# A change to a kernel

A Trainium2 kernel in Tile. Each change is traced through the code before it is run; then its result is given, and at the end why.

## The inputs

From the reference program:

~~~python
D_MODEL = 1024
BATCH = 1
SEQ = 256
DEPTH = 2
CHUNK = 64
Q_BLOCK = 128
N_BRANCH = 3
BRANCH_W = D_MODEL
EPS = 1e-6
FOX_HD = 64
FOX_HEADS = BRANCH_W // FOX_HD
SSM_HD = 64
SSM_HEADS = BRANCH_W // SSM_HD
SSM_W = SSM_HEADS * SSM_HD
SSM_GROUPS = 4
SSM_STATE = 128
SSM_CONV_K = 4
SSM_CONV_DIM = SSM_W + 2 * SSM_GROUPS * SSM_STATE
DIFF_HD = 64
DIFF_HEADS = BRANCH_W // (2 * DIFF_HD)
DIFF_QK_W = DIFF_HEADS * 2 * DIFF_HD
DIFF_V_W = DIFF_HEADS * 2 * DIFF_HD
ROPE_THETA = 500000.0
ROT_DIM = DIFF_HD // 4
SPLIT_SIZES = (
    BRANCH_W, BRANCH_W, BRANCH_W, FOX_HEADS, BRANCH_W,
    SSM_W, SSM_CONV_DIM, SSM_HEADS,
    DIFF_QK_W, DIFF_QK_W, DIFF_V_W, DIFF_V_W,
    N_BRANCH * D_MODEL,
)
N_IN = sum(SPLIT_SIZES)
kernel_name = 'hybrid_fox_ssd_diffattn_streaming'
_drawn_inputs = setup_inputs
def setup_inputs(seed: int = 0) -> dict:
    key = jax.random.key(seed)
    ks = jax.random.split(key, 16)
    f32 = jnp.float32
    x = jax.random.normal(ks[0], (BATCH, SEQ, D_MODEL), f32)
    norm_w = 1.0 + 0.02 * jax.random.normal(ks[1], (DEPTH, D_MODEL), f32)
    w_in = jax.random.normal(ks[2], (DEPTH, D_MODEL, N_IN), f32) * D_MODEL ** -0.5
    b_forget = jax.random.uniform(ks[3], (DEPTH, FOX_HEADS), f32, minval=1.0, maxval=4.0)
    conv_w = jax.random.normal(ks[4], (DEPTH, SSM_CONV_K, SSM_CONV_DIM), f32) * SSM_CONV_K ** -0.5
    conv_b = 0.01 * jax.random.normal(ks[5], (DEPTH, SSM_CONV_DIM), f32)
    dt0 = jnp.exp(jax.random.uniform(ks[6], (DEPTH, SSM_HEADS), f32,
                                     minval=math.log(1e-3), maxval=math.log(1e-1)))
    dt_bias = dt0 + jnp.log(-jnp.expm1(-dt0))
    a_log = jnp.log(jax.random.uniform(ks[7], (DEPTH, SSM_HEADS), f32, minval=1.0, maxval=16.0))
    d_skip = 1.0 + 0.02 * jax.random.normal(ks[8], (DEPTH, SSM_HEADS), f32)
    ssm_norm_w = 1.0 + 0.02 * jax.random.normal(ks[9], (DEPTH, SSM_W), f32)
    diff_lambda = 0.1 * jax.random.normal(ks[10], (DEPTH, 4, DIFF_HD), f32)
    subln_w = 1.0 + 0.02 * jax.random.normal(ks[11], (DEPTH, 2 * DIFF_HD), f32)
    w_branch = jax.random.normal(ks[12], (DEPTH, N_BRANCH, BRANCH_W, D_MODEL), f32) * BRANCH_W ** -0.5
    w_out = jax.random.normal(ks[13], (DEPTH, D_MODEL, D_MODEL), f32) * D_MODEL ** -0.5
    final_norm_w = 1.0 + 0.02 * jax.random.normal(ks[14], (D_MODEL,), f32)
    return {'x': x, 'norm_w': norm_w, 'w_in': w_in, 'b_forget': b_forget, 'conv_w': conv_w,
            'conv_b': conv_b, 'dt_bias': dt_bias, 'a_log': a_log, 'd_skip': d_skip,
            'ssm_norm_w': ssm_norm_w, 'diff_lambda': diff_lambda, 'subln_w': subln_w,
            'w_branch': w_branch, 'w_out': w_out, 'final_norm_w': final_norm_w}
def setup_inputs(seed=0):
    import zlib
    import numpy as np
    out = dict(_drawn_inputs(seed))
    spreads = {}
    factors = {'conv_b': 5.626,
     'd_skip': 6.725,
     'ssm_norm_w': 4.139,
     'diff_lambda': 4.025,
     'subln_w': 8.0,
     'final_norm_w': 2.873}
    for name, (base, spread) in spreads.items():
        noise = np.random.default_rng([zlib.crc32(name.encode()), seed]).standard_normal(out[name].shape)
        drawn = base * np.exp(spread * noise) if base else spread * noise
        out[name] = jnp.asarray(drawn.astype(out[name].dtype))
    for name, factor in factors.items():
        out[name] = (out[name] * factor).astype(out[name].dtype)
    return out
~~~

## The kernel

This version passes the check below.

~~~python
import math
from contextlib import ExitStack
import numpy as np
import concourse.bass as bass
import concourse.tile as tile
from concourse import mybir
from concourse.masks import make_identity
from concourse._compat import with_exitstack
F32 = mybir.dt.float32
F32R = mybir.dt.float32r
AF = mybir.ActivationFunctionType
ALU = mybir.AluOpType
AX = mybir.AxisListType
P = 128
D = 1024
T = 256
DEPTH = 2
EPS = 1e-6
NEG = -1.0e30
BIG = 3.0e38
KT = D // P
UNITS = 4
KU = KT // UNITS
FQ, FK, FV, FF, FG = 0, 1024, 2048, 3072, 3088
SZ, SX, SB, SC, SDT = 4112, 5136, 6160, 6672, 7184
DQ, DK, DV, DG, MG = 7200, 8224, 9248, 10272, 11296
BUDGET = 3.0
URGENT = 3000
WARM = 24
BEHIND = 1
ACTSQ = (2, 4)
def rope_tables():
    pos = np.arange(T, dtype=np.float32)
    inv = np.float32(500000.0) ** (-np.arange(0, 16, 2, dtype=np.float32) / np.float32(16))
    ang = (pos[:, None] * inv[None, :]).astype(np.float32)
    c, s = np.cos(ang).T, np.sin(ang).T
    cos = np.tile(np.concatenate([c, c]), (8, 1))
    sin = np.tile(np.concatenate([-s, s]), (8, 1))
    return np.ascontiguousarray(np.stack([cos, sin], axis=1).astype(np.float32))
def chunk_list():
    names = []
    names += [("fv0", [("w", FV, 512)]), ("fv1", [("w", FV + 512, 272)]),
              ("fv2", [("w", FV + 784, 240), ("w", FF, 16), ("w", SDT, 16)])]
    col = dict(fq0=FQ, fk0=FK, fg0=FG, fq1=FQ + 512, fk1=FK + 512, fg1=FG + 512,
               sB=SB, sC=SC, sx0=SX, sx1=SX + 512, sz0=SZ, sz1=SZ + 512,
               dq0=DQ, dk0=DK, dv0=DV, dv1=DV + 512, dq1=DQ + 512, dk1=DK + 512, dg0=DG, dg1=DG + 512)
    col.update({f"mg{n}{c}": MG + n * D + 512 * c for n in range(3) for c in range(2)})
    order = ["fq0", "fk0", "fg0", "fq1", "fk1", "fg1", "sB", "sC", "sx0", "sx1", "mg00", "mg01", "wb00", "wb01",
             "sz0", "sz1", "dq0", "dk0", "dv0", "dv1", "dq1", "dk1", "dg0", "dg1",
             "mg10", "mg11", "wb10", "wb11", "mg20", "mg21", "wb20", "wb21", "wo0", "wo1"]
    for k in order:
        if k in col:
            names.append((k, [("w", col[k], 512)]))
        elif k[:2] == "wb":
            names.append((k, [("b" + k[2], 512 * int(k[3]), 512)]))
        else:
            names.append((k, [("o", 512 * int(k[2]), 512)]))
    out, off = [], 0
    for l in range(DEPTH):
        for k, parts in names:
            n = sum(p[2] for p in parts)
            out.append((l, k, parts, off, n))
            off += D * n
    return out, off
def pack_weights(w_in, w_branch, w_out):
    chunks, total = chunk_list()
    flat = np.empty(total, w_in.dtype)
    for l, k, parts, off, n in chunks:
        src = []
        for t, c, m in parts:
            a = w_in[l] if t == "w" else w_out[l] if t == "o" else w_branch[l, int(t[1])]
            src.append(a[:, c:c + m])
        a = np.concatenate(src, axis=1) if len(src) > 1 else src[0]
        flat[off:off + D * n] = a.reshape(UNITS, KU, P, n).transpose(0, 2, 1, 3).reshape(-1)
    return flat
def pack_small(conv_w, conv_b, ssm_norm_w, subln_w):
    rows = np.concatenate([conv_w.reshape(DEPTH, 64, P), conv_b.reshape(DEPTH, 16, P),
                           ssm_norm_w.reshape(DEPTH, 8, P), subln_w.reshape(DEPTH, 1, P)], axis=1)
    return np.ascontiguousarray(rows.transpose(0, 2, 1))
@with_exitstack
def trunk(ctx: ExitStack, tc: tile.TileContext, x, norm_w, weights, small, vectors,
          final_norm_w, rope_t, out):
    nc = tc.nc
    V, S, G, PE = nc.vector, nc.scalar, nc.gpsimd, nc.tensor
    const = ctx.enter_context(tc.tile_pool(name="const", bufs=1))
    wraw = ctx.enter_context(tc.tile_pool(name="wraw", bufs=4))
    wsp = ctx.enter_context(tc.tile_pool(name="wsp", bufs=8))
    ap = ctx.enter_context(tc.tile_pool(name="ap", bufs=41))
    sp = ctx.enter_context(tc.tile_pool(name="sp", bufs=5))
    tp = ctx.enter_context(tc.tile_pool(name="tp", bufs=2))
    sm = ctx.enter_context(tc.tile_pool(name="sm", bufs=2))
    dr = ctx.enter_context(tc.tile_pool(name="dr", bufs=1, space=bass.MemoryType.DRAM))
    pp = ctx.enter_context(tc.tile_pool(name="pp", bufs=3, space=bass.MemoryType.PSUM))
    pq = ctx.enter_context(tc.tile_pool(name="pq", bufs=3, space=bass.MemoryType.PSUM))
    pt = ctx.enter_context(tc.tile_pool(name="pt", bufs=2, space=bass.MemoryType.PSUM))
    SMALL = nc.sync
    def a2(shape=None, dtype=F32):
        return ap.tile(shape or [P, 2, 256], dtype, name="a2")
    def rows():
        return [a2([P, 512]) for _ in range(2)]
    def halves():
        return tuple([a2(dtype=F32R) for _ in range(4)] for _ in range(2))
    def at(half, kt):
        return half[kt // 2][:, kt % 2, :]
    def bank(pool, name):
        return pool.tile([P, 512], F32, name=name)
    ident = const.tile([P, P], F32, name="ident")
    upper = const.tile([P, P], F32, name="upper")
    ones = const.tile([P, P], F32, name="ones")
    bmask = const.tile([P, 384], F32, name="bmask")
    mhalf = const.tile([P, 8], F32, name="mhalf")
    rot = const.tile([P, 2, T], F32, name="rot")
    def constants():
        make_identity(nc, ident)
        G.memset(ones, 1.0)
        G.memset(upper, 1.0)
        G.affine_select(out=upper, in_=upper, pattern=[[1, P]], compare_op=ALU.is_ge,
                        fill=0.0, base=0, channel_multiplier=-1)
        G.memset(bmask, 0.0)
        G.memset(bmask[0:64, 64:P], NEG)
        G.memset(bmask[0:64, 320:384], NEG)
        G.memset(mhalf, -0.5)
    par = [dict() for _ in range(DEPTH)]
    def load_params(l):
        d = par[l]
        lam_init = 0.8 - 0.6 * math.exp(-0.3 * l)
        pT = const.tile([P, 89], F32, name=f"pT{l}")
        nc.sync.dma_start(pT, small[l])
        br = const.tile([P, 320], F32, name=f"br{l}")
        nc.sync.dma_start(br, vectors[l].partition_broadcast(P))
        V.tensor_scalar(out=pT[:, 0:80], in0=pT[:, 0:80], scalar1=0.5, scalar2=None, op0=ALU.mult)
        V.tensor_scalar(out=pT[:, 88:89], in0=pT[:, 88:89], scalar1=0.5 * (1.0 - lam_init),
                        scalar2=None, op0=ALU.mult)
        d["conv"] = lambda j, k: pT[:, k * 16 + j:k * 16 + j + 1]
        d["convb"] = lambda j: pT[:, 64 + j:65 + j]
        d["snw"] = lambda j: pT[:, 80 + j:81 + j]
        d["subln"] = pT[:, 88:89]
        d["bias"] = br[:, 0:32]
        S.activation(out=br[:, 32:48], in_=br[:, 32:48], func=AF.Exp)
        d["ea"] = br[:, 32:48]
        d["dskip"] = br[:, 48:64]
        lv = br[:, 64:320].rearrange("p (a d) -> p a d", d=64)
        ls = const.tile([P, 2], F32, name=f"ls{l}")
        V.tensor_tensor(out=lv[:, 0::2, :], in0=lv[:, 0::2, :], in1=lv[:, 1::2, :], op=ALU.mult)
        V.tensor_reduce(out=ls, in_=lv[:, 0::2, :], axis=AX.X, op=ALU.add)
        S.activation(out=ls, in_=ls, func=AF.Exp)
        nlam = const.tile([P, 1], F32, name=f"nlam{l}")
        V.tensor_tensor(out=nlam, in0=ls[:, 1:2], in1=ls[:, 0:1], op=ALU.subtract)
        V.tensor_scalar(out=nlam, in0=nlam, scalar1=-lam_init, scalar2=None, op0=ALU.add)
        d["nlam"] = nlam
    def rstd_of(ss, n, eps, width):
        r = sm.tile([P, 8], F32, name="rstd")
        V.tensor_scalar(out=r[:, 0:width], in0=ss, scalar1=1.0 / n, scalar2=eps,
                        op0=ALU.mult, op1=ALU.add)
        G.tensor_tensor(out=r[:, 0:width], in0=r[:, 0:width], in1=mhalf[:, 0:width], op=ALU.pow)
        return r
    def split_bank(ps, hi, lo, scale=None):
        if scale is None:
            return (S.copy(out=hi, in_=ps),
                    V.tensor_tensor(out=lo, in0=ps, in1=hi.bitcast(F32), op=ALU.subtract))
        else:
            S.activation(out=hi, in_=ps, func=AF.Copy, scale=scale)
            V.scalar_tensor_tensor(out=lo, in0=ps, scalar=scale, in1=hi.bitcast(F32),
                                   op0=ALU.mult, op1=ALU.subtract)
    def split_rows(src, hi, lo, tt, c):
        ps = bank(pt, "pt")
        for j in range(4):
            PE.transpose(ps[:, j * P:(j + 1) * P], src[:, j * P:(j + 1) * P], ident)
        ts = slice(tt * P, (tt + 1) * P)
        p4 = ps.rearrange("p (i j t) -> p i j t", i=2, t=P)
        for i in range(2):
            last = split_bank(p4[:, i], hi[2 * c + i][:, :, ts], lo[2 * c + i][:, :, ts])
        return last
    def norm_scale(ss):
        V.tensor_reduce(out=ss[:, 0:1], in_=ss, axis=AX.X, op=ALU.add)
        return rstd_of(ss[:, 0:1], D, EPS, 1)
    def norm_apply(xt, xs, r, wb, c):
        V.scalar_tensor_tensor(out=xs[c], in0=xt[c], scalar=r[:, 0:1], in1=wb[c],
                               op0=ALU.mult, op1=ALU.mult)
    chunks, _ = chunk_list()
    def load_chunk(off, total, after=None, behind=()):
        units = []
        for u in range(UNITS):
            raw = wraw.tile([P, KU * 512], F32, name="raw")[:, 0:KU * total]
            o = off + u * KU * P * total
            ins = nc.sync.dma_start(raw, weights[o:o + KU * P * total].rearrange("(p f) -> p f", p=P)).ins
            if u == BEHIND:
                for late in behind:
                    tc.add_manual_dep(late, ins.name, mybir.DependencyInfo(
                        mybir.DependencyClass.NoSync, mybir.DependencyReason.DATA), reason="order")
            hi = wsp.tile([P, KU * 512], F32R, name="whi")[:, 0:KU * total]
            lo = wsp.tile([P, KU * 512], F32R, name="wlo")[:, 0:KU * total]
            with ExitStack() as es:
                if u > 0 and after:
                    for ins in after:
                        es.enter_context(tc.issue_after(ins))
                S.copy(out=hi, in_=raw)
                V.tensor_tensor(out=lo, in0=raw, in1=hi.bitcast(F32), op=ALU.subtract)
            units.append(tuple(t.rearrange("p (k n) -> p k n", k=KU) for t in (hi, lo)))
        return units, total
    ORDER = [(u, k, i) for u in range(UNITS) for k in range(KU) for i in range(3)]
    EARLY = [(u, k, i) for u, i in ((0, 0), (0, 1), (0, 2), (1, 0), (1, 2), (1, 1),
                                    (2, 0), (2, 2), (2, 1), (3, 0), (3, 2), (3, 1)) for k in range(KU)]
    def bform(ch, act, tt, order=ORDER):
        units, n = ch
        ahi, alo = act
        ps = bank(pp, "pp")
        for u, k, i in order:
            whi, wlo = units[u]
            kt = u * KU + k
            ts = slice(tt * P, (tt + 1) * P)
            a, w = ((ahi, whi), (ahi, wlo), (alo, whi))[i]
            PE.matmul(ps[:, 0:n], lhsT=at(a, kt)[:, ts], rhs=w[:, k, 0:n],
                      start=((u, k, i) == order[0]), stop=((u, k, i) == order[-1]))
        return ps
    def aform(ch, act, jj):
        units, n = ch
        ahi, alo = act
        ps = bank(pp, "pp")
        for u in range(UNITS):
            whi, wlo = units[u]
            for k in range(KU):
                kt = u * KU + k
                for j in range(2):
                    c0 = (2 * jj + j) * P
                    for i, (w, a) in enumerate(((whi, ahi), (whi, alo), (wlo, ahi))):
                        PE.matmul(ps[:, j * T:(j + 1) * T], lhsT=w[:, k, c0:c0 + P], rhs=at(a, kt),
                                  start=(kt == 0 and j == 0 and i == 0), stop=(kt == KT - 1 and j == 1 and i == 2))
        return ps
    scr_x = dr.tile([2, P, D], F32, name="scr_x")
    L = [dict() for _ in range(DEPTH)]
    def make_h(l, tt, xt, xs, ss, gap):
        st = L[l]
        if tt == 0:
            st["hT"] = halves()
        with tc.high_priority(URGENT):
            r = norm_scale(ss)
            for c in range(2):
                norm_apply(xt, xs, r, st["nwb"], c)
        yield gap
        with tc.high_priority(URGENT):
            for c in range(2):
                st["split"] = split_rows(xs[c], st["hT"][0], st["hT"][1], tt, c)
        st[f"h{tt}"] = True
    def load_nwb(l):
        L[l]["nwb"] = spread(norm_w[l])
    def spread(vec):
        tiles = rows()
        for c in range(2):
            nc.sync.dma_start(tiles[c], vec[512 * c:512 * c + 512].partition_broadcast(P))
        return tiles
    jobs = []
    slot = [0]
    def start_job(gen, *args):
        jobs.append([gen(*args), slot[0]])
    def pump(budget):
        slot[0] += 1
        i = 0
        while i < len(jobs):
            gen, ready = jobs[i]
            if ready > slot[0]:
                i += 1
                continue
            if budget <= 0 and not (len(jobs[i]) > 2):
                i += 1
                continue
            try:
                r = next(gen)
            except StopIteration:
                jobs.pop(i)
                continue
            if r == "wait":
                pass
            else:
                gap, cost = r if isinstance(r, tuple) else (r, 0.0)
                jobs[i][1] = slot[0] + gap
                budget -= cost
            i += 1
        return budget
    def need(l, *names):
        while any(k not in L[l] for k in names):
            yield "wait"
    def small_chain(l, ps_by_tt):
        st, pr = L[l], par[l]
        v = sm.tile([P, 2, 32], F32, name="sc_v", bufs=1)
        for tt in range(2):
            V.tensor_tensor(out=v[:, tt, :], in0=ps_by_tt[tt], in1=pr["bias"], op=ALU.add)
        V.tensor_scalar(out=v[:, :, 0:16], in0=v[:, :, 0:16], scalar1=-1.0, scalar2=None, op0=ALU.mult)
        m = sm.tile([P, 2, 32], F32, name="sc_m", bufs=1)
        V.scalar_tensor_tensor(out=m, in0=v, scalar=-1.0, in1=v, op0=ALU.mult, op1=ALU.min)
        S.activation(out=m, in_=m, func=AF.Exp)
        s = sm.tile([P, 2, 32], F32, name="sc_s", bufs=1)
        V.tensor_scalar(out=s, in0=m, scalar1=2.0, scalar2=None, op0=ALU.add)
        V.reciprocal(out=s, in_=s)
        V.tensor_tensor(out=s, in0=s, in1=m, op=ALU.mult)
        q = sm.tile([P, 2, 32], F32, name="sc_q", bufs=1)
        V.tensor_tensor(out=q, in0=s, in1=s, op=ALU.mult)
        p = sm.tile([P, 2, 32], F32, name="sc_p", bufs=1)
        V.tensor_scalar(out=p, in0=q, scalar1=2.0 / 15, scalar2=None, op0=ALU.mult)
        for c in (13, 11, 9, 7, 5, 3):
            V.scalar_tensor_tensor(out=p, in0=p, scalar=2.0 / c, in1=q, op0=ALU.add, op1=ALU.mult)
        V.scalar_tensor_tensor(out=p, in0=p, scalar=2.0, in1=s, op0=ALU.add, op1=ALU.mult)
        lm = sm.tile([P, 2, 32], F32, name="sc_l")
        V.scalar_tensor_tensor(out=lm, in0=v, scalar=0.0, in1=p, op0=ALU.max, op1=ALU.add)
        dt = sm.tile([P, 2, 16], F32, name="sc_dt")
        V.tensor_copy(dt, lm[:, :, 16:32])
        for tt in range(2):
            V.scalar_tensor_tensor(out=lm[:, tt, 16:32], in0=lm[:, tt, 16:32], scalar=-1.0,
                                   in1=pr["ea"], op0=ALU.mult, op1=ALU.mult)
        yield 2, 1.5
        ps = bank(pq, "pq")
        for tt in range(2):
            PE.matmul(ps[:, tt * 16:(tt + 1) * 16], lhsT=upper, rhs=lm[:, tt, 16:32],
                      start=True, stop=True)
        acs = sm.tile([P, 2, 16], F32, name="sc_acs")
        V.tensor_copy(acs, ps[:, 0:32].rearrange("p (t h) -> p t h", h=16))
        pf = bank(pq, "pq")
        PE.matmul(pf[0:32, 0:P], lhsT=lm[:, 0, :], rhs=upper, start=True, stop=True)
        PE.matmul(pf[0:32, P:T], lhsT=lm[:, 1, :], rhs=upper, start=True, stop=False)
        PE.matmul(pf[0:16, P:T], lhsT=lm[:, 0, 0:16], rhs=ones, start=False, stop=True)
        cum = sm.tile([32, T], F32, name="sc_cum", bufs=1)
        V.tensor_copy(cum, pf[0:32, 0:T])
        V.tensor_scalar(out=cum[0:16], in0=cum[0:16], scalar1=8.0, scalar2=None, op0=ALU.mult)
        scr = dr.tile([32, T], F32, name=f"scr{l}")
        SMALL.dma_start(scr, cum)
        st.update(dt=dt, acs=acs, scr=scr)
    SPANS = ((0, slice(0, P)), (1, slice(P, 384)))
    def scores(st, pre, b, sc, bias, nm, rs, held):
        j, q, k = b % 2, st[f"{pre}q{b // 2}"], st[f"{pre}k{b // 2}"]
        ps = [bank(pq, "pq") for _ in range(2)]
        for o, qs, n in ((0, slice(0, P), P), (P, slice(P, T), T)):
            for i in range(2):
                r = slice(64 * i, 64 * i + 64)
                mm = PE.matmul(ps[i][:, o:o + n], lhsT=q[r, j, qs], rhs=k[r, j, 0:n], start=True, stop=True)
                if o + i == 0:
                    tc.add_manual_dep(mm.ins, held.name, mybir.DependencyInfo(
                        mybir.DependencyClass.Sync, mybir.DependencyReason.DATA), reason="place for the scores")
        for i in range(2):
            for t, sl in SPANS:
                V.tensor_tensor_reduce(out=sc[:, i, sl], in0=ps[i][:, sl], in1=bias(i)[:, sl], scale=-0.125,
                                       scalar=BIG, op0=ALU.add, op1=ALU.min, accum_out=nm[:, i, t:t + 1])
            for t, sl in SPANS:
                S.activation(out=sc[:, i, sl], in_=sc[:, i, sl], func=AF.Exp, scale=-1.0,
                             bias=nm[:, i, t:t + 1], accum_out=rs[:, i, t:t + 1])
    def fox(l):
        st = L[l]
        yhi, ylo = halves()
        st["_yA"] = [(yhi, ylo), 0]
        for b in range(8):
            start_job(fox_pair, l, b, yhi, ylo)
    def fox_pair(l, b, yhi, ylo):
        st = L[l]
        hb, j = b // 2, b % 2
        yield from need(l, "scr")
        sc = sp.tile([P, 2, 384], F32, name="sc")
        rows = st["scr"][2 * b:2 * b + 2, :]
        SMALL.dma_start(sc[:, :, 0:P], rows[:, 0:P].partition_broadcast(P))
        SMALL.dma_start(sc[:, :, P:384], rows.partition_broadcast(P))
        for i in (0, 2):
            v = sc[:, :, i * P:(i + 1) * P]
            held = G.affine_select(out=v, in_=v, pattern=[[0, 2], [-1, P]], compare_op=ALU.is_ge,
                                   fill=NEG, base=0, channel_multiplier=1).ins
        yield 1, 0.0
        yield from need(l, f"fq{hb}", f"fk{hb}")
        nm = sm.tile([P, 2, 2], F32, name="nm")
        rs = sm.tile([P, 2, 2], F32, name="rs")
        scores(st, "f", b, sc, lambda i: sc[:, i, :], nm, rs, held)
        ri = sm.tile([P, 2, 2], F32, name="ri")
        V.reciprocal(out=ri, in_=rs)
        V.tensor_scalar(out=ri, in0=ri, scalar1=0.5, scalar2=None, op0=ALU.mult)
        for i in range(2):
            for t, sl in SPANS:
                V.tensor_scalar(out=sc[:, i, sl], in0=sc[:, i, sl], scalar1=ri[:, i, t:t + 1],
                                scalar2=None, op0=ALU.mult)
        yield 2, 2.2
        yield from need(l, "fv", f"fg{hb}")
        pTs = []
        for i in range(2):
            ps = bank(pq, "pq")
            for t in range(3):
                PE.transpose(ps[:, t * P:(t + 1) * P], sc[:, i, t * P:(t + 1) * P], ident)
            pT = tp.tile([P, 384], F32, name="pT", bufs=3)
            done = S.copy(out=pT, in_=ps[:, 0:384]).ins
            pTs.append(pT)
        yield 1, 0.0
        po = bank(pt, "pt")
        with tc.high_priority(URGENT):
            for t, o, n in ((0, 0, T), (1, P, P)):
                for i in range(2):
                    h = 2 * b + i
                    mm = PE.matmul(po[64 * i:64 * i + 64, o:T],
                                   lhsT=st["fv"][t][h // 8][:, h % 8 * 64:(h % 8 + 1) * 64],
                                   rhs=pTs[i][:, t * T:t * T + n], start=(t == 0), stop=(t == 1))
                    if t + i == 0:
                        tc.add_manual_dep(mm.ins, done.name, mybir.DependencyInfo(
                            mybir.DependencyClass.Sync, mybir.DependencyReason.DATA), reason="both heads")
        yt = sc[:, 0, 0:T]
        V.tensor_tensor(out=yt, in0=po[:, 0:T], in1=st[f"fg{hb}"][:, j, :], op=ALU.mult)
        S.copy(out=at(yhi, b), in_=yt)
        V.tensor_tensor(out=at(ylo, b), in0=yt, in1=at(yhi, b).bitcast(F32), op=ALU.subtract)
        st["_yA"][1] += 1
        if st["_yA"][1] == 8:
            st["yA"] = st["_yA"][0]
        yield 1, 0.75
    def conv_tile(l, u, xc, j):
        pr = par[l]
        S.activation(out=xc, in_=u, func=AF.Identity, scale=pr["conv"](j, 3), bias=pr["convb"](j))
        for k in (2, 1, 0):
            s = 3 - k
            V.scalar_tensor_tensor(out=xc[:, s:T], in0=u[:, 0:T - s], scalar=pr["conv"](j, k),
                                   in1=xc[:, s:T], op0=ALU.mult, op1=ALU.add)
    def ssd(l):
        st = L[l]
        st["_s"] = dict(n=0)
        start_job(ssd_cb, l)
        for c in range(2):
            for tt in range(2):
                start_job(ssd_x, l, c, tt)
        for g in range(4):
            start_job(ssd_group, l, g)
        for tt in range(2):
            start_job(ssd_norm, l, tt)
    def ssd_cb(l):
        st = L[l]
        yield from need(l, "sB", "sC")
        yield 1
        bT, cT = st["sB"], st["sC"]
        cb = []
        for gp in range(2):
            ps = bank(pq, "pq")
            for i in range(2):
                for b in range(2):
                    o = (2 * i + b) * P
                    PE.matmul(ps[:, o:o + P], lhsT=bT[gp][:, i, b * P:(b + 1) * P],
                              rhs=cT[gp][:, i, b * P:(b + 1) * P], start=True, stop=True)
            m = sm.tile([P, 4, P], F32, name="cb")
            V.tensor_tensor(out=m, in0=ps.rearrange("p (a b) -> p a b", b=P),
                            in1=upper.unsqueeze(1).broadcast_to([P, 4, P]), op=ALU.mult)
            cb.append(m)
        ps = bank(pt, "pt")
        for g in range(4):
            PE.transpose(ps[:, g * P:(g + 1) * P], bT[g // 2][:, g % 2, 0:P], ident)
        btok = sm.tile([P, 512], F32, name="btok", bufs=1)
        S.copy(out=btok, in_=ps)
        e1 = sm.tile([P, 16], F32, name="e1")
        S.activation(out=e1, in_=st["acs"][:, 1, :], func=AF.Exp)
        st.update(cb=cb, btok=btok, e1=e1)
        yield 1, 1.2
    def ssd_x(l, c, tt):
        st, pr = L[l], par[l]
        yield from need(l, f"sx{c}", "dt")
        yield 1
        xc = st[f"sx{c}"]
        if c == 0:
            st[f"xdt{tt}"] = []
            st[f"ys{tt}"] = []
        xdt, y = a2([P, 512]), a2([P, 512])
        st[f"xdt{tt}"].append(xdt)
        st[f"ys{tt}"].append(y)
        ps = bank(pt, "pt")
        for j in range(4):
            PE.transpose(ps[:, j * P:(j + 1) * P], xc[j // 2][:, j % 2, tt * P:(tt + 1) * P], ident)
        p3 = ps.rearrange("p (h d) -> p h d", d=64)
        hs = slice(8 * c, 8 * c + 8)
        o3 = lambda t: t.rearrange("p (h d) -> p h d", d=64)
        V.tensor_tensor(out=o3(xdt), in0=p3,
                        in1=st["dt"][:, tt, hs].unsqueeze(2).broadcast_to([P, 8, 64]), op=ALU.mult)
        V.tensor_tensor(out=o3(y), in0=p3,
                        in1=pr["dskip"][:, hs].unsqueeze(2).broadcast_to([P, 8, 64]), op=ALU.mult)
        st[f"x{c}{tt}"] = True
        yield 1, 1.2
    def ssd_group(l, g):
        st = L[l]
        c = g // 2
        yield from need(l, "acs", "cb", f"x{c}0", f"x{c}1")
        acs = st["acs"]
        dc = [a2() for _ in range(2)]
        for k in range(2):
            r0 = 16 + 4 * g + 2 * k
            SMALL.dma_start(dc[k], st["scr"][r0:r0 + 2, :].partition_broadcast(P))
        yield 1
        if g % 2 == 0:
            st[f"xdd{c}"], st[f"st0{c}"] = rows()
        xdd, st0 = st[f"xdd{c}"], st[f"st0{c}"]
        xdt = [st["xdt0"][c], st["xdt1"][c]]
        y = [st["ys0"][c], st["ys1"][c]]
        ds = sm.tile([P, 4], F32, name="ds")
        for k in range(2):
            V.tensor_tensor(out=ds[:, 2 * k:2 * k + 2], in0=dc[k][:, :, P - 1],
                            in1=acs[:, 0, 4 * g + 2 * k:4 * g + 2 * k + 2], op=ALU.subtract)
        S.activation(out=ds, in_=ds, func=AF.Exp)
        gs = slice(256 * (g % 2), 256 * (g % 2) + 256)
        for i in range(4):
            for b in range(2):
                bs = slice(b * P, (b + 1) * P)
                V.tensor_scalar(out=dc[i // 2][:, i % 2, bs], in0=dc[i // 2][:, i % 2, bs],
                                scalar1=acs[:, b, 4 * g + i:4 * g + i + 1], scalar2=0.0,
                                op0=ALU.subtract, op1=ALU.min)
        for k in range(2):
            S.activation(out=dc[k], in_=dc[k], func=AF.Exp)
        V.tensor_tensor(out=xdd[:, gs].rearrange("p (h d) -> p h d", d=64),
                        in0=xdt[0][:, gs].rearrange("p (h d) -> p h d", d=64),
                        in1=ds.unsqueeze(2).broadcast_to([P, 4, 64]), op=ALU.mult)
        for k in range(2):
            V.tensor_tensor(out=dc[k], in0=dc[k],
                            in1=st["cb"][c][:, 2 * (g % 2):2 * (g % 2) + 2, :].rearrange("p b k -> p (b k)")
                            .unsqueeze(1).broadcast_to([P, 2, 256]), op=ALU.mult)
        yield 2, 3.2
        ps = bank(pt, "pt")
        PE.matmul(ps[:, 0:256], lhsT=st["btok"][:, g * P:(g + 1) * P], rhs=xdd[:, gs], start=True, stop=True)
        S.copy(out=st0[:, gs], in_=ps[:, 0:256])
        ps = bank(pq, "pq")
        for b in range(2):
            for i in range(4):
                h = 4 * (g % 2) + i
                PE.matmul(ps[:, b * 256 + i * 64:b * 256 + (i + 1) * 64],
                          lhsT=dc[i // 2][:, i % 2, b * P:(b + 1) * P], rhs=xdt[b][:, h * 64:(h + 1) * 64],
                          start=True, stop=True)
        for b in range(2):
            V.tensor_tensor(out=y[b][:, gs], in0=y[b][:, gs], in1=ps[:, b * 256:(b + 1) * 256], op=ALU.add)
        yield 1, 0.7
        ps = bank(pq, "pq")
        PE.matmul(ps[:, 0:256], lhsT=st["sC"][c][:, g % 2, P:T], rhs=st0[:, gs], start=True, stop=True)
        tmp = xdd[:, gs]
        V.tensor_tensor(out=tmp.rearrange("p (h d) -> p h d", d=64),
                        in0=ps[:, 0:256].rearrange("p (h d) -> p h d", d=64),
                        in1=st["e1"][:, 4 * g:4 * g + 4].unsqueeze(2).broadcast_to([P, 4, 64]), op=ALU.mult)
        V.tensor_tensor(out=y[1][:, gs], in0=y[1][:, gs], in1=tmp, op=ALU.add)
        st["_s"]["n"] += 1
        if st["_s"]["n"] == 4:
            st["ysd"] = True
        yield 1, 0.7
    def ssd_norm(l, tt):
        st = L[l]
        yield from need(l, "ysd", "sz")
        y = st[f"ys{tt}"]
        for c in range(2):
            V.tensor_tensor(out=y[c], in0=y[c], in1=st["sz"][tt][c], op=ALU.mult)
        ss = sm.tile([P, 4], F32, name="ss4")
        part = lambda t, g: t[g // 2][:, 256 * (g % 2):256 * (g % 2) + 256]
        for g in range(4):
            S.activation(out=part(st["xdt0"], g), in_=part(y, g), func=AF.Square, accum_out=ss[:, g:g + 1])
        r = rstd_of(ss, 256, 4.0 * EPS, 4)
        yield 1, 1.2
        for g in range(4):
            V.tensor_scalar(out=part(y, g), in0=part(y, g), scalar1=r[:, g:g + 1], scalar2=None, op0=ALU.mult)
        yield 1, 0.8
        if tt == 1:
            start_job(transposed, l, "yB", [st["ys0"], st["ys1"]], lambda j: par[l]["snw"](j))
    def transposed(l, name, y, scale):
        yield 1
        yhi, ylo = halves()
        for j2 in range(4):
            ps = bank(pt, "pt")
            for i in range(2):
                j = 2 * j2 + i
                for tt in range(2):
                    PE.transpose(ps[:, i * T + tt * P:i * T + (tt + 1) * P], y[tt][j // 4][:, j % 4 * P:(j % 4 + 1) * P], ident)
            for i in range(2):
                j = 2 * j2 + i
                split_bank(ps[:, i * T:(i + 1) * T], at(yhi, j), at(ylo, j), scale(j))
            if j2 == 3:
                L[l][name] = (yhi, ylo)
            if j2 % 2:
                yield (1, 1.6)
    swap = [i ^ 8 for i in range(32)]
    def rope(l, c):
        st = L[l]
        q, k = st[f"_dq{c}"], st[f"_dk{c}"]
        rp = tp.tile([P, 2, T], F32, name="rp", bufs=1)
        views = []
        for hp_ in range(2):
            for t, src in enumerate((q, k)):
                for m in range(2):
                    b0 = 64 * hp_ + 32 * t + 16 * m
                    views.append((rp[b0:b0 + 16], src[hp_][64 * m:64 * m + 16]))
        for d_, s_ in views:
            SMALL.dma_start(d_, s_)
        yield 1
        sw = tp.tile([P, 2, T], F32, name="sw")
        V.stream_shuffle(out=sw, in_=rp, mask=swap)
        V.tensor_tensor(out=sw, in0=sw, in1=rot[:, 1, :].unsqueeze(1).broadcast_to([P, 2, T]), op=ALU.mult)
        V.tensor_tensor(out=rp, in0=rp, in1=rot[:, 0, :].unsqueeze(1).broadcast_to([P, 2, T]), op=ALU.mult)
        V.tensor_tensor(out=rp, in0=rp, in1=sw, op=ALU.add)
        for d_, s_ in views:
            SMALL.dma_start(s_, d_)
        yield 2, 2.4
        for key, src in (("dq", q), ("dk", k)):
            for jj in range(2):
                st[f"{key}{2 * c + jj}"] = src[jj]
        yield 1, 0.0
    def diff(l):
        L[l]["_d"] = 0
        for h in range(8):
            start_job(diff_head, l, h)
    def diff_head(l, h):
        st, pr = L[l], par[l]
        yield from need(l, f"dq{h // 2}", f"dk{h // 2}")
        sc = sp.tile([P, 2, 384], F32, name="sc")
        held = G.memset(sc[:, 0, 0:1], 0.0).ins
        nm = sm.tile([P, 2, 2], F32, name="dnm")
        rs = sm.tile([P, 2, 2], F32, name="drs")
        scores(st, "d", h, sc, lambda i: bmask, nm, rs, held)
        ri = sm.tile([P, 2, 2], F32, name="dri")
        V.reciprocal(out=ri, in_=rs)
        V.tensor_scalar(out=ri[:, 1, :], in0=ri[:, 1, :], scalar1=pr["nlam"], scalar2=None, op0=ALU.mult)
        for t, sl in SPANS:
            V.tensor_scalar(out=sc[:, 1, sl], in0=sc[:, 1, sl], scalar1=ri[:, 1, t:t + 1], scalar2=None,
                            op0=ALU.mult)
            V.scalar_tensor_tensor(out=sc[:, 0, sl], in0=sc[:, 0, sl], scalar=ri[:, 0, t:t + 1],
                                   in1=sc[:, 1, sl], op0=ALU.mult, op1=ALU.add)
        yield 2, 2.3
        yield from need(l, "dv", "dg")
        hc, hs = h // 4, slice(h % 4 * P, (h % 4 + 1) * P)
        if f"yd{hc}" not in st:
            st[f"yd{hc}"] = rows()
        ps = bank(pq, "pq")
        for t in range(3):
            PE.transpose(ps[:, t * P:(t + 1) * P], sc[:, 0, t * P:(t + 1) * P], ident)
        pT = tp.tile([P, 384], F32, name="pT", bufs=3)
        S.copy(out=pT, in_=ps[:, 0:384])
        yield 1, 0.0
        v0, v1 = (v[hc] for v in st["dv"])
        po = bank(pt, "pt")
        PE.matmul(po[:, 0:P], lhsT=pT[:, 0:P], rhs=v0[:, hs], start=True, stop=True)
        PE.matmul(po[:, P:T], lhsT=pT[:, P:T], rhs=v0[:, hs], start=True, stop=False)
        PE.matmul(po[:, P:T], lhsT=pT[:, T:384], rhs=v1[:, hs], start=False, stop=True)
        ss = sm.tile([P, 2], F32, name="ss2")
        junk = sc[:, 1, 0:P]
        for tt in range(2):
            S.activation(out=junk, in_=po[:, tt * P:(tt + 1) * P], func=AF.Square, accum_out=ss[:, tt:tt + 1])
        r = rstd_of(ss, P, EPS, 2)
        for tt in range(2):
            V.scalar_tensor_tensor(out=st[f"yd{hc}"][tt][:, hs], in0=po[:, tt * P:(tt + 1) * P],
                                   scalar=r[:, tt:tt + 1], in1=st["dg"][tt][hc][:, hs],
                                   op0=ALU.mult, op1=ALU.mult)
        st["_d"] += 1
        yield 1, 0.5
        if st["_d"] == 8 and "_dt" not in st:
            st["_dt"] = True
            start_job(transposed, l, "yC", [[st[f"yd{c}"][tt] for c in range(2)] for tt in range(2)],
                      lambda j: pr["subln"])
    def plan(l):
        st = L[l]
        items = []
        def slot_of(key, tt, c):
            tiles = st.setdefault("_" + key, [{}, {}])[tt]
            if c not in tiles:
                tiles[c] = a2([P, 512])
            return tiles[c]
        def v_evac(key, c0, n, last, extra=None):
            def f(tt, ps):
                S.copy(out=slot_of(key, tt, c0 // 512)[:, c0 % 512:c0 % 512 + n], in_=ps[:, 0:n])
                if extra:
                    extra(tt, ps)
                if last and tt == 1:
                    st[key] = st["_" + key]
            return f
        def fv_small(tt, ps):
            st.setdefault("_sm", {})[tt] = ps
            if tt == 1:
                start_job(small_chain, l, [st["_sm"][t][:, 240:272] for t in range(2)])
        def gate_evac(key, c0, last):
            def f(tt, ps):
                t = slot_of(key, tt, c0 // 512)
                S.activation(out=t, in_=ps, func=AF.Tanh, scale=0.5)
                V.scalar_tensor_tensor(out=t, in0=t, scalar=1.0, in1=ps, op0=ALU.add, op1=ALU.mult)
                if last and tt == 1:
                    st[key] = st["_" + key]
            return f
        def mg_evac(nb, c):
            def f(tt, ps):
                if tt == 0:
                    st[f"mg{nb}{c}"] = rows()
                S.activation(out=st[f"mg{nb}{c}"][tt], in_=ps, func=AF.Tanh, scale=0.5)
            return f
        def t_evac(key):
            def f(jj, ps):
                t = a2()
                S.copy(out=t, in_=ps.rearrange("p (a t) -> p a t", t=T))
                st[f"{key[0:2]}{2 * int(key[2]) + jj}"] = t
            return f
        def r_evac(key):
            def f(jj, ps):
                t = a2()
                st.setdefault("_" + key, []).append(t)
                S.copy(out=t, in_=ps.rearrange("p (a t) -> p a t", t=T))
                if jj == 1 and key[:2] == "dk":
                    start_job(rope, l, int(key[2]))
            return f
        def g_evac(key):
            def f(jj, ps):
                t = a2()
                p3 = ps.rearrange("p (a t) -> p a t", t=T)
                S.activation(out=t, in_=p3, func=AF.Tanh, scale=0.5)
                V.scalar_tensor_tensor(out=t, in0=t, scalar=1.0, in1=p3, op0=ALU.add, op1=ALU.mult)
                st[f"{key[0:2]}{2 * int(key[2]) + jj}"] = t
            return f
        def c_evac(key, j0):
            def f(jj, ps):
                t = a2()
                u = tp.tile([P, 2, T], F32, name="sw")
                S.copy(out=u, in_=ps.rearrange("p (a t) -> p a t", t=T))
                for i in range(2):
                    conv_tile(l, u[:, i, :], t[:, i, :], j0 + 2 * jj + i)
                S.activation(out=u, in_=t, func=AF.Tanh)
                V.scalar_tensor_tensor(out=t, in0=u, scalar=1.0, in1=t, op0=ALU.add, op1=ALU.mult)
                st.setdefault("_" + key, []).append(t)
                if jj == 1:
                    st[key] = st["_" + key]
            return f
        def merge(tt):
            if tt == 0:
                st["mT"] = halves()
            yield 1
            with tc.high_priority(URGENT):
                for c in range(2):
                    split_rows(st[f"m{c}"][tt], st["mT"][0], st["mT"][1], tt, c)
            st[f"mT{tt}"] = True
        def wb_evac(nb, c):
            def f(tt, ps):
                t = st[f"mg{nb}{c}"][tt]
                if nb == 0 and tt == 0:
                    st[f"m{c}"] = st[f"mg{nb}{c}"]
                m = st[f"m{c}"][tt]
                V.scalar_tensor_tensor(out=t, in0=t, scalar=1.0, in1=ps, op0=ALU.add, op1=ALU.mult)
                if nb > 0:
                    V.tensor_tensor(out=m, in0=m, in1=t, op=ALU.add)
                if nb == 2 and c == 1:
                    start_job(merge, tt)
            return f
        def wo_evac(c):
            def f(tt, ps):
                xr = st["xres"][tt]
                if c == 0:
                    st[f"xs{tt}"] = (rows(), sm.tile([P, 4], F32, name="ss"))
                xs, ss = st[f"xs{tt}"]
                last = l + 1 == DEPTH
                with tc.high_priority(URGENT):
                    for q in range(2):
                        qs = slice(256 * q, 256 * q + 256)
                        V.scalar_tensor_tensor(out=xr[c][:, qs], in0=ps[:, qs], scalar=0.5,
                                               in1=xr[c][:, qs], op0=ALU.mult, op1=ALU.add)
                        S.activation(out=xs[c][:, qs], in_=xr[c][:, qs], func=AF.Square,
                                     accum_out=ss[:, 2 * c + q:2 * c + q + 1])
                if c == 1 and not last:
                    for cc in range(2):
                        SMALL.dma_start(scr_x[tt][:, 512 * cc:512 * cc + 512], xr[cc])
                    start_job(make_h, l + 1, tt, xr, xs, ss, 1)
                if c == 1 and last:
                    with tc.high_priority(URGENT):
                        xw = a2([P, 512])
                        V.tensor_tensor(out=xw, in0=xr[1], in1=st["fw"][1], op=ALU.mult)
                        r = norm_scale(ss)
                        S.activation(out=xs[1], in_=xw, func=AF.Copy, scale=r[:, 0:1])
                        norm_apply(xr, xs, r, st["fw"], 0)
                        for cc in range(2):
                            oc = slice(512 * cc, 512 * cc + 512)
                            nc.sync.dma_start(out[0, tt * P:(tt + 1) * P, oc], xs[cc])
            return f
        def start(gen):
            return lambda: gen(l)
        def h():
            return st["hT"]
        def A(key, ev, pre=None, act=h, wait=None):
            items.append(dict(kind="A", n=1, act=act, evac=[ev], pre=pre, wait=wait, l=l, key=key))
        def B(key, evs, act=h, pre=None, wait=None, flag="h"):
            items.append(dict(kind="B", n=len(evs), act=act, evac=evs, pre=pre, wait=wait, l=l, key=key, flag=flag))
        B("fv0", [v_evac("fv", 0, 512, False), v_evac("fv", 512, 272, False)])
        B("fv2", [v_evac("fv", 784, 240, True, fv_small)])
        A("fq0", t_evac("fq0"), pre=start(fox))
        A("fk0", t_evac("fk0"))
        A("fg0", g_evac("fg0"))
        A("fq1", t_evac("fq1"))
        A("fk1", t_evac("fk1"))
        A("fg1", g_evac("fg1"))
        A("sB", c_evac("sB", 8), pre=start(ssd))
        A("sC", c_evac("sC", 12))
        A("sx0", c_evac("sx0", 0))
        A("sx1", c_evac("sx1", 4))
        def mgroup(nb):
            for c in range(2):
                B(f"mg{nb}{c}", [mg_evac(nb, c)])
        def wgroup(nb, key):
            for c in range(2):
                B(f"wb{nb}{c}", [wb_evac(nb, c)], act=lambda: st[key], wait=key)
        mgroup(0)
        wgroup(0, "yA")
        for c in range(2):
            B(f"sz{c}", [gate_evac("sz", 512 * c, c == 1)])
        A("dq0", r_evac("dq0"), pre=start(diff))
        A("dk0", r_evac("dk0"))
        for c in range(2):
            B(f"dv{c}", [v_evac("dv", 512 * c, 512, c == 1)])
        A("dq1", r_evac("dq1"))
        A("dk1", r_evac("dk1"))
        for c in range(2):
            B(f"dg{c}", [gate_evac("dg", 512 * c, c == 1)])
        mgroup(1)
        wgroup(1, "yB")
        mgroup(2)
        def load_res():
            st["xres"] = [rows() for _ in range(2)]
            for tt in range(2):
                src = x[0, tt * P:(tt + 1) * P, :] if l == 0 else scr_x[tt]
                for c in range(2):
                    nc.sync.dma_start(st["xres"][tt][c], src[:, 512 * c:512 * c + 512])
            if l + 1 < DEPTH:
                load_nwb(l + 1)
            else:
                st["fw"] = spread(final_norm_w)
        B("wb20", [wb_evac(2, 0), wb_evac(2, 1)], act=lambda: st["yC"], pre=load_res, wait="yC")
        B("wo0", [wo_evac(0), wo_evac(1)], act=lambda: st["mT"], flag="mT")
        return items
    items = plan(0) + plan(1)
    queue = list(chunks)
    loaded = []
    def prefetch(n, after=None, behind=()):
        while queue and n > 0:
            l_, k_, _, off, m = queue.pop(0)
            loaded.append((l_, k_, load_chunk(off, m, after, behind)))
            n -= 1
    constants()
    xt = [rows() for _ in range(2)]
    def load_x(tt):
        for c in range(2):
            cs = slice(512 * c, 512 * c + 512)
            yield nc.sync.dma_start(xt[tt][c], x[0, tt * P:(tt + 1) * P, cs]).ins
    warm = bank(pq, "pq")
    for i in range(WARM):
        PE.transpose(warm[:, (i % 4) * P:(i % 4 + 1) * P], ident, ident)
    list(load_x(0))
    load_nwb(0)
    x1 = list(load_x(1))
    for tt in range(2):
        xs, ss = rows(), sm.tile([P, 4], F32, name="ss")
        with tc.high_priority(URGENT):
            for q in range(4):
                qs = slice(256 * (q % 2), 256 * (q % 2) + 256)
                a, b = xs[q // 2][:, qs], xt[tt][q // 2][:, qs]
                if q < ACTSQ[tt]:
                    S.activation(out=a, in_=b, func=AF.Square, accum_out=ss[:, q:q + 1])
                else:
                    V.tensor_tensor_reduce(out=a, in0=b, in1=b, scale=1.0,
                                           scalar=0.0, op0=ALU.mult, op1=ALU.add, accum_out=ss[:, q:q + 1])
        g = make_h(0, tt, xt[tt], xs, ss, 1)
        next(g)
        if tt == 0:
            for _ in g:
                pass
            prefetch(1, [i.ins for i in L[0]["split"]], x1)
            prefetch(1)
        else:
            jobs.append([g, 1])
    for idx, it in enumerate(items):
        if it["key"] == "dq0" and it["l"] == 0:
            with tc.issue_after(L[0]["split"][0].ins), tc.issue_after(L[0]["split"][1].ins):
                load_params(1)
            nc.sync.dma_start(rot, rope_t)
        if it["pre"]:
            it["pre"]()
        l = it["l"]
        if it["wait"]:
            n = 0
            while it["wait"] not in L[l]:
                assert jobs
                pump(100.0)
                n += 1
            if n > 1:
                print("forced", l, it["key"], n)
        prefetch(it["n"])
        got = [loaded.pop(0) for _ in range(it["n"])]
        assert got[0][:2] == (l, it["key"]), (got[0][:2], it["key"])
        if idx == 0:
            ch, act = got[0][2], it["act"]()
            it["evac"][0](0, bform(ch, act, 0, EARLY))
            while "h1" not in L[0]:
                pump(BUDGET)
            it["evac"][0](1, bform(ch, act, 1))
            pump(BUDGET)
            got, it["evac"] = got[1:], it["evac"][1:]
            with tc.issue_after(L[0]["split"][0].ins), tc.issue_after(L[0]["split"][1].ins):
                load_params(0)
        for s in range(2):
            for (_, _, ch), ev in zip(got, it["evac"]):
                if it["kind"] == "A":
                    ev(s, aform(ch, it["act"](), s))
                else:
                    while f"{it['flag']}{s}" not in L[l]:
                        pump(100.0)
                    ev(s, bform(ch, it["act"](), s))
                pump(BUDGET)
    while jobs:
        pump(100.0)
def kernel(x, norm_w, w_in, b_forget, conv_w, conv_b, dt_bias, a_log, d_skip, ssm_norm_w, diff_lambda,
           subln_w, w_branch, w_out, final_norm_w):
    import concourse.bacc as bacc
    from concourse.bass_utils import run_bass_kernel_spmd
    g = np.ascontiguousarray
    vectors = np.concatenate([b_forget, dt_bias, a_log, d_skip, np.reshape(diff_lambda, (DEPTH, 256))], axis=1)
    named = [("x", x), ("norm_w", norm_w),
             ("weights", pack_weights(np.asarray(w_in), np.asarray(w_branch), np.asarray(w_out))),
             ("small", pack_small(*(np.asarray(a) for a in (conv_w, conv_b, ssm_norm_w, subln_w)))),
             ("vectors", vectors), ("final_norm_w", final_norm_w), ("rope", rope_tables())]
    nc = bacc.Bacc("TRN2", target_bir_lowering=False, num_devices=1)
    arrays, args = {}, []
    for name, a in named:
        a = g(a)
        arrays[f"in_{name}_dram"] = a
        args.append(nc.dram_tensor(f"in_{name}_dram", a.shape, mybir.dt.from_np(a.dtype),
                                   kind="ExternalInput").ap())
    args.append(nc.dram_tensor("out_0_dram", (1, T, D), F32, kind="ExternalOutput").ap())
    with tile.TileContext(nc, schedule_with_timeline_sim=True) as tc:
        trunk(tc, *args)
    r = run_bass_kernel_spmd(nc, [arrays], core_ids=[0])
    return r.results[0]["out_0_dram"]
~~~

## The check

Each version is built for the chip and then run in the instruction-level simulator with its race detector on. The run must end, and the outputs must be finite and agree with the reference within bounds. A version can fail by a data race, a semaphore race, a deadlock, NaN or inf, wrong values, a read of memory that it has not written, or a refusal by the build. The simulator fills memory that was never written with NaN and refuses most reads of bytes that still belong to an earlier tile. Tile gives a tile its slot at its first write; tiles of one tag take their slots in the order in which the code first writes them, while other ready work may be reordered; a deadlock over slots is found when the kernel is built.

## Change 1, to the kernel above

~~~diff
--- before.py
+++ after.py
@@ -91,8 +91,7 @@
     sm = ctx.enter_context(tc.tile_pool(name="sm", bufs=2))
     dr = ctx.enter_context(tc.tile_pool(name="dr", bufs=1, space=bass.MemoryType.DRAM))
     pp = ctx.enter_context(tc.tile_pool(name="pp", bufs=3, space=bass.MemoryType.PSUM))
-    pq = ctx.enter_context(tc.tile_pool(name="pq", bufs=3, space=bass.MemoryType.PSUM))
-    pt = ctx.enter_context(tc.tile_pool(name="pt", bufs=2, space=bass.MemoryType.PSUM))
+    pq = ctx.enter_context(tc.tile_pool(name="pq", bufs=5, space=bass.MemoryType.PSUM))
     SMALL = nc.sync
     def a2(shape=None, dtype=F32):
         return ap.tile(shape or [P, 2, 256], dtype, name="a2")
@@ -163,7 +162,7 @@
             V.scalar_tensor_tensor(out=lo, in0=ps, scalar=scale, in1=hi.bitcast(F32),
                                    op0=ALU.mult, op1=ALU.subtract)
     def split_rows(src, hi, lo, tt, c):
-        ps = bank(pt, "pt")
+        ps = bank(pq, "pq")
         for j in range(4):
             PE.transpose(ps[:, j * P:(j + 1) * P], src[:, j * P:(j + 1) * P], ident)
         ts = slice(tt * P, (tt + 1) * P)
@@ -383,7 +382,7 @@
             done = S.copy(out=pT, in_=ps[:, 0:384]).ins
             pTs.append(pT)
         yield 1, 0.0
-        po = bank(pt, "pt")
+        po = bank(pq, "pq")
         with tc.high_priority(URGENT):
             for t, o, n in ((0, 0, T), (1, P, P)):
                 for i in range(2):
@@ -437,7 +436,7 @@
             V.tensor_tensor(out=m, in0=ps.rearrange("p (a b) -> p a b", b=P),
                             in1=upper.unsqueeze(1).broadcast_to([P, 4, P]), op=ALU.mult)
             cb.append(m)
-        ps = bank(pt, "pt")
+        ps = bank(pq, "pq")
         for g in range(4):
             PE.transpose(ps[:, g * P:(g + 1) * P], bT[g // 2][:, g % 2, 0:P], ident)
         btok = sm.tile([P, 512], F32, name="btok", bufs=1)
@@ -457,7 +456,7 @@
         xdt, y = a2([P, 512]), a2([P, 512])
         st[f"xdt{tt}"].append(xdt)
         st[f"ys{tt}"].append(y)
-        ps = bank(pt, "pt")
+        ps = bank(pq, "pq")
         for j in range(4):
             PE.transpose(ps[:, j * P:(j + 1) * P], xc[j // 2][:, j % 2, tt * P:(tt + 1) * P], ident)
         p3 = ps.rearrange("p (h d) -> p h d", d=64)
@@ -502,20 +501,26 @@
                         in0=xdt[0][:, gs].rearrange("p (h d) -> p h d", d=64),
                         in1=ds.unsqueeze(2).broadcast_to([P, 4, 64]), op=ALU.mult)
         for k in range(2):
-            V.tensor_tensor(out=dc[k], in0=dc[k],
-                            in1=st["cb"][c][:, 2 * (g % 2):2 * (g % 2) + 2, :].rearrange("p b k -> p (b k)")
-                            .unsqueeze(1).broadcast_to([P, 2, 256]), op=ALU.mult)
+            done = V.tensor_tensor(out=dc[k], in0=dc[k],
+                                   in1=st["cb"][c][:, 2 * (g % 2):2 * (g % 2) + 2, :].rearrange("p b k -> p (b k)")
+                                   .unsqueeze(1).broadcast_to([P, 2, 256]), op=ALU.mult).ins
         yield 2, 3.2
-        ps = bank(pt, "pt")
+        ps = bank(pq, "pq")
         PE.matmul(ps[:, 0:256], lhsT=st["btok"][:, g * P:(g + 1) * P], rhs=xdd[:, gs], start=True, stop=True)
         S.copy(out=st0[:, gs], in_=ps[:, 0:256])
         ps = bank(pq, "pq")
-        for b in range(2):
-            for i in range(4):
-                h = 4 * (g % 2) + i
-                PE.matmul(ps[:, b * 256 + i * 64:b * 256 + (i + 1) * 64],
-                          lhsT=dc[i // 2][:, i % 2, b * P:(b + 1) * P], rhs=xdt[b][:, h * 64:(h + 1) * 64],
-                          start=True, stop=True)
+        with tc.high_priority(URGENT):
+            for b in range(2):
+                for i in range(4):
+                    h = 4 * (g % 2) + i
+                    for half in range(2):
+                        q0 = b * P + 64 * half
+                        mm = PE.matmul(ps[64 * half:64 * half + 64, b * 256 + i * 64:b * 256 + (i + 1) * 64],
+                                       lhsT=dc[i // 2][:, i % 2, q0:q0 + 64], rhs=xdt[b][:, h * 64:(h + 1) * 64],
+                                       start=True, stop=True)
+                        if b + i + half == 0:
+                            tc.add_manual_dep(mm.ins, done.name, mybir.DependencyInfo(
+                                mybir.DependencyClass.Sync, mybir.DependencyReason.DATA), reason="all heads")
         for b in range(2):
             V.tensor_tensor(out=y[b][:, gs], in0=y[b][:, gs], in1=ps[:, b * 256:(b + 1) * 256], op=ALU.add)
         yield 1, 0.7
@@ -551,7 +556,7 @@
         yield 1
         yhi, ylo = halves()
         for j2 in range(4):
-            ps = bank(pt, "pt")
+            ps = bank(pq, "pq")
             for i in range(2):
                 j = 2 * j2 + i
                 for tt in range(2):
@@ -621,7 +626,7 @@
         S.copy(out=pT, in_=ps[:, 0:384])
         yield 1, 0.0
         v0, v1 = (v[hc] for v in st["dv"])
-        po = bank(pt, "pt")
+        po = bank(pq, "pq")
         PE.matmul(po[:, 0:P], lhsT=pT[:, 0:P], rhs=v0[:, hs], start=True, stop=True)
         PE.matmul(po[:, P:T], lhsT=pT[:, P:T], rhs=v0[:, hs], start=True, stop=False)
         PE.matmul(po[:, P:T], lhsT=pT[:, T:384], rhs=v1[:, hs], start=False, stop=True)
~~~

### Trace

1. Hunks in order.
 - Pools: `pt` (2 banks) goes, and `pq` grows from 3 to 5. With `pp` at 3 the total stays 8 banks of 2 KiB.
 - `split_rows`, `fox_pair`'s `po`, the `btok` bank of `ssd_cb`, `ssd_x`, `transposed` and `diff_head`'s `po` move from tag `pt` to tag `pq`.
 - `ssd_group`: the last `dc` multiply is named `done`, and the state bank moves to `pq`. The eight y matmuls become sixteen with M = 64, under high priority, the first one tied to `done`.

2. Capacity: 3 + 5 = 8 banks, which is exactly PSUM. Each tile is `[P, 512]` F32, one bank. This closes.

3. Split matmuls in `ssd_group`. First trip b=0, i=0, half=0: q0=0, output partitions 0:64, columns 0:64. Middle trip b=1, i=0, half=0: q0=128, partitions 0:64, columns 256:320. Last trip b=1, i=3, half=1: q0=192, `lhsT` columns 192:256 of 256, partitions 64:128, columns 448:512. Each partition and column pair is written once. Output row 64·half+r takes key b·128+64·half+r, as the full matmul did. Starts at 0 and 64 are legal column tiles.

4. Could `start=True` in one piece spoil another in the same bank? The Trainium skill (PSUM) says that the flag clears bits of the bank on the written quadrants, not data. Every piece is a group of one matmul, so nothing accumulates afterwards. The pieces use all 128 rows of the array and differ only in column tile, which may share a bank. This closes.

5. `done` is the k=1 multiply, issued a segment earlier in code, so the added edge points back and makes no cycle by itself. Its `.ins.name` use matches the call in `scores`. This closes.

6. The shared tag changes slot order. Tiles of a tag are first written in code order, so each former `pt` tile must now wait for the first write of every earlier `pq` tile. Does any earlier `pq` tile wait on something that only a later former `pt` tile can release? `scores` ties its first matmul to `held`, a write into `sc`, and `sc` has `bufs=5`. The order of `po` against later score banks decides this.

7. Fox, layer 0, with t counting pumps and t=0 the one that runs `small_chain` first. At t=2 `scr` appears and all eight pairs write `sc` in code. f0 and f1 score at t=3, f2 and f3 at t=4. f0 and f1 transpose at t=5, and their `po` comes at t=6. f2 and f3 have `po` at t=7. f4 and f5 need `fq2` and `fk2`, so they score only at t=9. f5's `sc`, the sixth, needs f0's release, and f0's `po` is earlier in code. This closes.

8. `pT` has three slots, and f0 and f1 make four. f1's second transpose bank is held until f0's `po` reads its `pT` tiles. `po` of f0 is the next `pq` tile, and the copied banks of f0 are free. This closes.

9. SSD: no bank is live across a yield. Around t=24 the live `a2` tiles are hT 8, yA 8, sC 2, xdt and ys 8, dc 6, xdd and st0 4, mg 4: 40 against 41. No blocked `pq` write was found there.

10. Diff, layer 0. After `dk0` s=1, `rope` 0 runs. Its DMAs come in that pump, its arithmetic in the next, and the flags two pumps later (call that pump r). At r+1, the `dv1` s=1 pump, h0 scores (budget 3.0 to 0.7) and h1 scores (to -1.6). At r+2, h2 and h3 score. They then wait at `need(l, "dv", "dg")`, because `dg` is set only after `dg1` s=1. Four `sc` tiles stay live.

11. `rope` 1 starts at `dk1` s=1 and issues its DMAs in that pump. The `dg0` s=0 pump does the arithmetic with `yield 2, 2.4`. The `dg1` s=0 pump sets `dq2`, `dk2` and the rest, but `rope` sits after the heads in `jobs`, so h4 still waits there.

12. The pump after `dg1` s=1: `gate_evac` has just set `dg`. h0, h1, h2 and h3 each transpose into a `pq` bank and yield `1, 0.0`, so the budget stays 3.0. h4 finds `dq2` and `dk2`, takes the fifth `sc`, scores, and leaves 0.7. Since 0.7 > 0, h5 also runs: its `sc` is the sixth, then `held = G.memset(sc[:, 0, 0:1], 0.0).ins`, then two score banks. The budget becomes -1.6.

13. Only the next pump reaches `po = bank(pq, "pq")` of h0. Code order on tag `pq` is therefore transposes h0 to h3, scores h4, scores h5, `po` h0. That `po` cannot be first written before both score banks of h5.

14. h5's first score matmul waits for `held`. `held` is the first write of the sixth `sc` tile and needs one of h0 to h4 released. h0's `sc` is accessed again by `junk = sc[:, 1, 0:P]`, written by `S.activation` from `po`, so its release needs h0's `po`. h1, h2 and h3 also end with their own `po`, later still. h4's transposes and `po` come later too.

15. Could more free banks get past this? Five slots do not help, since the block is first-write order and not bank count. Could the extra `pT` demand matter? h3's `pT` is the fourth and also waits on `po` h0, a second wait inside the same knot. Could the `po` matmuls run ahead as ready work? They would be a later first write on the same tag, which is barred.

16. Did the earlier code meet this cycle? There `po` of h0 was a `pt` tile, ordered only against `pt` tiles whose writes did not wait for h5. It could be written while h5's `pq` banks waited, which freed `sc`. That separation is what the change removes.

17. Remaining places: `transposed` and `split_rows` each write and evacuate a bank within a segment. `make_h` for tt=1 depends on `x1`, which is held behind chunk DMA unit 1. That DMA needs only a `wraw` slot, so nothing there closes a ring.

18. Weighing: the split matmuls are numerically equivalent and legal. The ring h5 score banks → `held` → sixth `sc` slot → h0's `junk` read of `po` → `po` bank behind h5's score banks follows from fixed code order, whatever the timing. It is expected to show as a slot deadlock while the kernel is built, before any value is computed.

Verdict before the run: it deadlocks (chance of passing: 4 in 100).

### Result

The version deadlocked.

~~~text
DeadlockException: Deadlock detected!
Tile sc_4142 (needed by I-4143, InstMemset from kernel.py::605) is waiting for a slot of tag 'sc' (without tag= or offset=, a tile's tag is its name) of pool 'sp' (bufs=5); all of that tag's slots are held by sc_3557, sc_3582, sc_3682, sc_3707, sc_4117.
Tile pT_4115 (needed by I-4116, InstTensorCopy from kernel.py::626) is waiting for a slot of tag 'pT' (without tag= or offset=, a tile's tag is its name) of pool 'tp' (bufs=3); all of that tag's slots are held by pT_4097, pT_4103, pT_4109.
Tile pp_4507 (needed by I-4508, InstMatmult from kernel.py::212) is waiting for a slot of tag 'pp' (without tag= or offset=, a tile's tag is its name) of pool 'pp' (bufs=3); all of that tag's slots are held by pp_4292, pp_4381, pp_4439.
Tile whi_4485 (needed by I-4487, InstTensorCopy from kernel.py::196) is waiting for a slot of tag 'whi' (without tag= or offset=, a tile's tag is its name) of pool 'wsp' (bufs=8); all of that tag's slots are held by whi_4169, whi_4175, whi_4181, whi_4187, whi_4359, whi_4365, whi_4371, whi_4377.
Tile raw_4573 (needed by I-4574, InstDMACopy from kernel.py::185) is waiting for a slot of tag 'raw' (without tag= or offset=, a tile's tag is its name) of pool 'wraw' (bufs=4); all of that tag's slots are held by raw_4483, raw_4489, raw_4495, raw_4501.
If the tiles on a line above must be live at the same time, raise bufs= for their tag or give some of them another tag.
  line 918, in kernel: with tile.TileContext(nc, schedule_with_timeline_sim=True) as tc:
~~~

## Trying a fix

Steps 13 and 14 found it: `sc_4142` is h5's sixth tile, sc_3557 to sc_4117 belong to h0 to h4, and `pT_4115` is h3's. Both `po` banks, which release `sc` and `pT`, need a tag apart from `pq`; fox shares the hazard.

~~~diff
--- before.py
+++ after.py
@@ -92,5 +92,6 @@
     dr = ctx.enter_context(tc.tile_pool(name="dr", bufs=1, space=bass.MemoryType.DRAM))
     pp = ctx.enter_context(tc.tile_pool(name="pp", bufs=3, space=bass.MemoryType.PSUM))
-    pq = ctx.enter_context(tc.tile_pool(name="pq", bufs=5, space=bass.MemoryType.PSUM))
+    pq = ctx.enter_context(tc.tile_pool(name="pq", bufs=4, space=bass.MemoryType.PSUM))
+    pt = ctx.enter_context(tc.tile_pool(name="pt", bufs=1, space=bass.MemoryType.PSUM))
     SMALL = nc.sync
     def a2(shape=None, dtype=F32):
@@ -383,5 +384,5 @@
             pTs.append(pT)
         yield 1, 0.0
-        po = bank(pq, "pq")
+        po = bank(pt, "pt")
         with tc.high_priority(URGENT):
             for t, o, n in ((0, 0, T), (1, P, P)):
@@ -627,5 +628,5 @@
         yield 1, 0.0
         v0, v1 = (v[hc] for v in st["dv"])
-        po = bank(pq, "pq")
+        po = bank(pt, "pt")
         PE.matmul(po[:, 0:P], lhsT=pT[:, 0:P], rhs=v0[:, hs], start=True, stop=True)
         PE.matmul(po[:, P:T], lhsT=pT[:, P:T], rhs=v0[:, hs], start=True, stop=False)
~~~

`po` of h0 no longer stands behind h5's score banks, so it can be written, free `pT` and let `junk` finish, which releases `sc`. PSUM stays at 3 + 4 + 1 = 8 banks. The single `pt` bank is filled and read within one segment. The remaining risk is that a former `pt` tile still in `pq`, in layer 1 for instance, closes a ring through `a2` slots, or that a later fault was hidden. No such ring shows in the code order. Chance of passing: 86 in 100.

The patched version passed the check.

The run confirms that with both `po` banks in `pt` the build and the simulator's checks pass; the patched version was not run on a chip. The patch cures the fault and gives up part of the merge: `pq` falls from five to four banks, and one is reserved for `po`. "Both `po` banks [...] need a tag apart from `pq`" is too strong: step 7 puts f0's `po` before f5's scores, and no run tested the fox hunk alone.

## Why change 1 failed

The deciding rule is the check's statement that tiles of one tag are first written in the order in which the code writes them, however many banks are free. The message names no `pq` tile, so that link comes from the code. In the passing kernel `po` was a `pt` tile, ordered only against tiles that did not wait for the blocked scores.

On a chip. The build stops while the instructions are being ordered, so no program exists and nothing reaches a chip.

The trace in hindsight. Steps 12 to 14 decided it and hold: six diff `sc` tiles are asked for before h0's `po`, and the shared tag puts that `po` behind h5's score banks. Step 15's second wait is borne out by the message's `pT` line. Step 9 rested on a tile estimate, "40 against 41", that no printed line or message confirms. Step 3 misnames an index: the columns of `lhsT` that select the output rows are query positions, which `cb` took from `sC`, and the keys are the contracted partitions; the placement it gives is right. The patched version keeps the split matmuls and their tie to `done`, so the check accepts what steps 3 to 5 closed.

To carry over. When two PSUM tags are merged, write out the first-write order of the joined tag across the generator pumps. Check whether a tile that frees an SBUF slot now stands behind one whose first write waits for that slot; the bank total does not show this.
